# A change to a kernel

A Trainium2 kernel in Tile. Each change is traced through the code before it is run; then its result is given, and at the end why.

## The inputs

From the reference program:

~~~python
D_MODEL = 1024
BATCH = 1
SEQ = 1024
DEPTH = 2
N_META = 16
D_MIX = 1024
FOURIER_HEADS = 4
FOURIER_HEAD_DIM = 64
D_FOURIER = FOURIER_HEADS * FOURIER_HEAD_DIM
POOL_WINDOWS = (2, 4, 8, 16)
N_POOL_GROUPS = 4
POOL_GROUP_DIM = 64
D_POOL = N_POOL_GROUPS * POOL_GROUP_DIM
MLA_HEADS = 4
QK_NOPE_DIM = 128
QK_ROPE_DIM = 64
V_HEAD_DIM = 128
D_ATTN = MLA_HEADS * V_HEAD_DIM
Q_LORA_RANK = 384
KV_LORA_RANK = 256
ROPE_THETA = 10000.0
QUERY_BLOCK = 128
NORM_EPS = 1e-6
IN_SIZES = (D_FOURIER, D_FOURIER, D_POOL, D_POOL, Q_LORA_RANK, KV_LORA_RANK, QK_ROPE_DIM, D_ATTN)
D_IN = 2 * D_FOURIER + 2 * D_POOL + Q_LORA_RANK + KV_LORA_RANK + QK_ROPE_DIM + D_ATTN
kernel_name = "hymba_fnet_pool_mla_encoder"
_drawn_inputs = setup_inputs
def setup_inputs(seed: int = 0) -> dict:
    key = jax.random.key(seed)
    ks = jax.random.split(key, 13)
    f32 = jnp.float32
    nrm = lambda k, shape, fan: jax.random.normal(k, shape, f32) * (fan ** -0.5)
    return {
        "x": jax.random.normal(ks[0], (BATCH, SEQ, D_MODEL), f32),
        "meta_tokens": jax.random.normal(ks[1], (N_META, D_MODEL), f32),
        "norm_w": 1.0 + 0.02 * jax.random.normal(ks[2], (DEPTH, D_MODEL), f32),
        "w_in": nrm(ks[3], (DEPTH, D_MODEL, D_IN), D_MODEL),
        "fourier_w": nrm(ks[4], (DEPTH, FOURIER_HEADS, FOURIER_HEAD_DIM, FOURIER_HEAD_DIM), FOURIER_HEAD_DIM),
        "pool_w": nrm(ks[5], (DEPTH, N_POOL_GROUPS, POOL_GROUP_DIM, POOL_GROUP_DIM), POOL_GROUP_DIM),
        "pool_scale": 1.0 + 0.02 * jax.random.normal(ks[6], (DEPTH, D_POOL), f32),
        "q_norm_w": 1.0 + 0.02 * jax.random.normal(ks[7], (DEPTH, Q_LORA_RANK), f32),
        "w_uq": nrm(ks[8], (DEPTH, Q_LORA_RANK, MLA_HEADS * (QK_NOPE_DIM + QK_ROPE_DIM)), Q_LORA_RANK),
        "kv_norm_w": 1.0 + 0.02 * jax.random.normal(ks[9], (DEPTH, KV_LORA_RANK), f32),
        "w_ukv": nrm(ks[10], (DEPTH, KV_LORA_RANK, MLA_HEADS * (QK_NOPE_DIM + V_HEAD_DIM)), KV_LORA_RANK),
        "w_out": nrm(ks[11], (DEPTH, D_MIX, D_MODEL), D_MIX),
        "final_norm_w": 1.0 + 0.02 * jax.random.normal(ks[12], (D_MODEL,), f32),
    }
def setup_inputs(seed=0):
    import zlib
    import numpy as np
    out = dict(_drawn_inputs(seed))
    spreads = {}
    factors = {'norm_w': 4.224,
     'pool_scale': 7.785,
     'q_norm_w': 8.0,
     'kv_norm_w': 8.0,
     'final_norm_w': 2.888}
    for name, (base, spread) in spreads.items():
        noise = np.random.default_rng([zlib.crc32(name.encode()), seed]).standard_normal(out[name].shape)
        drawn = base * np.exp(spread * noise) if base else spread * noise
        out[name] = __import__('jax').numpy.asarray(drawn.astype(out[name].dtype))
    for name, factor in factors.items():
        out[name] = (out[name] * factor).astype(out[name].dtype)
    return out
~~~

## The kernel

This version passes the check below. Parts that the changes do not touch are left out, as marked.

~~~python
import math
from contextlib import ExitStack
import concourse.bass as bass
import concourse.tile as tile
from concourse import mybir
from concourse.masks import make_identity
from concourse._compat import with_exitstack
F32 = mybir.dt.float32
F32R = mybir.dt.float32r
AF = mybir.ActivationFunctionType
ALU = mybir.AluOpType
AX = mybir.AxisListType
P = 128
L = 1040
META = 16
DEPTH = 2
D = 1024
KC = D // P
HEADS = 4
EPS = 1e-6
SCALE = 192.0 ** -0.5
NF = 262
COL = dict(f=0, fg=256, p=512, pg=768, cq=1024, ckv=1408, kr=1664, ag=1728)
FULL = [(0, 348), (348, 348), (696, 344)]
REAL = [(0, 512), (512, 512)]
V_NORM, V_PS, V_Q, V_KV, V_FIN = 0, 16, 20, 26, 30
NVEC = 38
def fp(ap):
    return ap.bitcast(F32)
@with_exitstack
def hymba_encoder(ctx: ExitStack, tc: tile.TileContext, ht, win, wkr, vecs, fw, pw, wuq, wuk, wuv,
                  wout, cos_t, sin_t, dft_t, feat_t, fix_t, out):
    nc = tc.nc
    ctr = [0]
    def nm(s):
        ctr[0] += 1
        return f"{s}_{ctr[0]}"
    const = ctx.enter_context(tc.tile_pool(name="const", bufs=1))
    sl_pool = ctx.enter_context(tc.tile_pool(name="slabs", bufs=NSLAB))
    w_pool = ctx.enter_context(tc.tile_pool(name="weights", bufs=7))
    k2_pool = ctx.enter_context(tc.tile_pool(name="mid", bufs=NMID))
    sm_pool = ctx.enter_context(tc.tile_pool(name="small", bufs=4))
    psum = ctx.enter_context(tc.tile_pool(name="psum", bufs=6, space=bass.MemoryType.PSUM))
    dram = ctx.enter_context(tc.tile_pool(name="scratch", bufs=1, space=bass.MemoryType.DRAM))
    def slab(name, dt=F32, shape=(P, 1056)):
        return sl_pool.tile(list(shape), dt, tag="slab", name=nm(name))
    def mid(name, shape, dt=F32R):
        return k2_pool.tile(list(shape), dt, tag="mid", name=nm(name))
    def small(name, shape, bufs=4):
        return sm_pool.tile(list(shape), F32, tag=name, name=nm(name), bufs=bufs)
    def bank(tag="mm"):
        return psum.tile([P, 512], F32, tag=tag, name=nm(tag), bufs=NMM if tag == "mm" else 8 - NMM)
    def mm(o, a, b, first, last):
        nc.tensor.matmul(o, a, b, start=first, stop=last)
    def mm3(o, wh, wl, xh, xl, first, last):
        mm(o, wh, xh, first, False)
        mm(o, wh, xl, False, False)
        mm(o, wl, xh, False, last)
    def hilo(hi, lo, src):
        nc.scalar.copy(hi, src)
        nc.vector.tensor_tensor(lo, src, fp(hi), ALU.subtract)
    ident = const.tile([P, P], F32, name="ident")
    make_identity(nc, ident)
    ones = const.tile([P, P], F32R, name="ones")
    nc.gpsimd.memset(fp(ones), 1.0)
    vec = const.tile([P, NVEC], F32, name="vec")
    fix = const.tile([P, 2, 16], F32, name="fix")
    def col(base, i):
        return vec[:, base + i:base + i + 1]
    jobs = []
    for l in range(DEPTH):
        for name in ("ckv", "kr", "p", "pg", "f", "fg", "ag", "cq"):
            if name == "kr":
                for hf in range(2):
                    jobs.append(("kr", wkr[l, :, 4 * hf:4 * hf + 4, :], 4, 64))
                continue
            halves = [(t, hf) for t in range({"ag": 4, "cq": 3}.get(name, 2)) for hf in range(2)]
            if l == 0 and name == "ckv":
                halves = [(0, 0), (1, 0), (0, 1), (1, 1)]
            for t, hf in halves:
                jobs.append(("w", win[l, TILE_OF[name] + t, :, 4 * hf:4 * hf + 4, :], 4, 128))
        for h in range(HEADS):
            jobs.append(("w", wuk[l, h], 2, 128))
        for o in range(KC):
            jobs.append(("w", wout[l, o, :, 0:4, :], 4, 128))
        for t in (4, 5):
            jobs.append(("w", wuq[l, t], 3, 128))
        for k in range(2):
            jobs.append(("w", wuv[l, k].unsqueeze(1), 1, 512))
        for t in range(4):
            jobs.append(("w", wuq[l, t], 3, 128))
        for o in range(KC):
            jobs.append(("pair", wout[l, o, :, 4:8, :], 4, 128))
    raw, split = {}, {}
    pos = [0, 0, 0]
    def w_load(upto):
        while pos[0] < min(upto, len(jobs)):
            kind, src, k, m = jobs[pos[0]]
            t = w_pool.tile([P, k, m], F32, tag="raw", name=nm("wraw"), bufs=3)
            nc.sync.dma_start(t, src)
            raw[pos[0]] = t
            pos[0] += 1
    def w_split(upto):
        while pos[1] < min(upto, len(jobs)):
            i = pos[1]
            kind, src, k, m = jobs[i]
            r = raw.pop(i)
            if kind == "kr":
                t = w_pool.tile([P, k, 2 * m], F32R, tag="whl", name=nm("whl"))
                hilo(t[:, :, 0:m], t[:, :, m:2 * m], r)
                split[i] = (t, None)
            elif kind == "pair":
                t = slab("wp", F32R, (P, 2, k, m))
                hilo(t[:, 0], t[:, 1], r)
                split[i] = (t[:, 0], t[:, 1])
            else:
                hi = w_pool.tile([P, k, m], F32R, tag="whl", name=nm("whi"))
                lo = w_pool.tile([P, k, m], F32R, tag="whl", name=nm("wlo"))
                hilo(hi, lo, r)
                split[i] = (hi, lo)
            pos[1] += 1
    def w_get():
        i = pos[2]
        ahead = i + 1
        while ahead < min(i + 3, len(jobs)) and jobs[ahead][0] != "pair":
            ahead += 1
        w_load(ahead)
        w_split(ahead)
        w_load(ahead + 2)
        pos[2] += 1
        return split.pop(i)
    def inv_rms(ssq, n, count, eps_row=None, alloc=None, mul=1.0):
        alloc = alloc or slab
        v, y, t = alloc("v"), alloc("y"), alloc("nt")
        if n > 512:
            sh, sl = alloc("sh", F32R), alloc("sl", F32R)
            hilo(sh[:, :n], sl[:, :n], ssq[:, :n])
        for c0, m in (FULL if n == L else REAL if n == L - META else [(0, n)]):
            b = bank("t")
            if n > 512:
                mm(b[:, :m], ones, sh[:, c0:c0 + m], True, False)
                mm(b[:, :m], ones, sl[:, c0:c0 + m], False, True)
            else:
                mm(b[:, :m], fp(ones), ssq[:, c0:c0 + m], True, True)
            if eps_row is None:
                nc.vector.tensor_scalar(v[:, c0:c0 + m], b[:, :m], 1.0 / count, EPS, ALU.mult, ALU.add)
            else:
                nc.vector.scalar_tensor_tensor(v[:, c0:c0 + m], b[:, :m], 1.0 / count, eps_row[:, c0:c0 + m],
                                               ALU.mult, ALU.add)
        nc.scalar.activation(y[:, :n], v[:, :n], AF.Abs_reciprocal_sqrt)
        nc.scalar.activation(t[:, :n], y[:, :n], AF.Square)
        nc.vector.scalar_tensor_tensor(t[:, :n], t[:, :n], -0.5 * mul, v[:, :n], ALU.mult, ALU.mult)
        nc.vector.scalar_tensor_tensor(y[:, :n], t[:, :n], 1.5 * mul, y[:, :n], ALU.add, ALU.mult)
        return v, y
    def add_square(acc, x, n):
        q = slab("sq")
        nc.scalar.activation(q[:, :n], x[:, :n], AF.Square)
        if acc is None:
            return q
        nc.vector.tensor_tensor(acc[:, :n], acc[:, :n], q[:, :n], ALU.add)
        return acc
    def norm_in(l, k, hh, hl, h):
        w = col(V_NORM, 8 * l + k)
        nc.scalar.activation(hh, h, AF.Copy, scale=w)
        nc.vector.scalar_tensor_tensor(hl, h, w, fp(hh), ALU.mult, ALU.subtract)
    h1_d = dram.tile([KC, P, L], F32, name="h1_d")
    part_d = [dram.tile([KC, P, L], F32, name=f"part_d{l}") for l in range(DEPTH)]
    gate_d = [dram.tile([HEADS, P, L], F32, name=f"gate_d{l}") for l in range(DEPTH)]
    HH, hs, ssq = [], [], None
    nc.sync.dma_start(vec, vecs)
    w_load(1)
    for k in range(KC):
        h = slab("h")
        for c0, n in (FULL if k == 0 else [(0, L)]):
            nc.sync.dma_start(h[:, c0:c0 + n], ht[k, :, c0:c0 + n])
            if k == 0 and c0 == 0:
                w_load(2)
        hs.append(h)
        if k == 3:
            w_load(3)
    for k in range(KC):
        hh, hl = slab("hh", F32R), slab("hl", F32R)
        for c0, n in (FULL if k == 0 else [(0, L)]):
            norm_in(0, k, hh[:, c0:c0 + n], hl[:, c0:c0 + n], hs[k][:, c0:c0 + n])
        HH.append((hh, hl))
# ... lines 186 to 189 left out
    hs = []
    nc.sync.dma_start(fix, fix_t)
    for l in range(DEPTH):
        off = 0 if l == 0 else META
        NQ = L - off
        CQ = FULL if l == 0 else REAL
        h_src = ht if l == 0 else h1_d
        def in_tile(chunks, o0, evac):
            bs = [bank() for _ in chunks]
            for hf in range(2):
                hi, lo = w_get()
                for (c0, n), b in zip(chunks, bs):
                    for kk in range(4):
                        k = 4 * hf + kk
                        xh = HH[k][0][:, o0 + c0:o0 + c0 + n]
                        xl = HH[k][1][:, o0 + c0:o0 + c0 + n]
                        mm3(b[:, :n], hi[:, kk, :], lo[:, kk, :], xh, xl, k == 0, k == KC - 1)
                if hf == 0:
                    yield
            for (c0, n), b in zip(chunks, bs):
                evac(b[:, :n], c0, n)
        def run(gen):
            for _ in gen:
                pass
        def raw_tile(chunks, o0):
            z = slab("z")
            return z, in_tile(chunks, o0, lambda b, c0, n: nc.scalar.copy(z[:, c0:c0 + n], b))
        def scaled_tile(chunks, o0, shift=0, fn=None):
            z = slab("u")
            def evac(b, c0, n):
                o = z[:, shift + c0:shift + c0 + n]
                nc.vector.tensor_tensor(o, b, R[:, o0 + c0:o0 + c0 + n], ALU.mult)
                if fn is not None:
                    nc.scalar.activation(o, o, fn)
            return z, in_tile(chunks, o0, evac)
        def tile_now(pair):
            run(pair[1])
            return pair[0]
        zk = []
        if l == 0:
            zk = [slab("z"), slab("z")]
            bs = [[bank() for _ in FULL] for _ in range(2)]
            for hf in range(2):
                ws = [w_get(), w_get()]
                for kk in range(4):
                    k = 4 * hf + kk
                    for (hi, lo), bt in zip(ws, bs):
                        for (c0, n), b in zip(FULL, bt):
                            mm3(b[:, :n], hi[:, kk, :], lo[:, kk, :], HH[k][0][:, c0:c0 + n], HH[k][1][:, c0:c0 + n],
                                k == 0, k == KC - 1)
            for z, bt in zip(zk, bs):
                for (c0, n), b in zip(FULL, bt):
                    nc.scalar.copy(z[:, c0:c0 + n], b[:, :n])
            del ws, bs
            vh, R = inv_rms(ssq, L, D)
        else:
            zk.append(tile_now(raw_tile(FULL, 0)))
            vh, R = inv_rms(ssq, L, D)
            zk.append(tile_now(raw_tile(FULL, 0)))
        er = slab("er")
        nc.vector.tensor_scalar(er[:, :L], vh[:, :L], EPS, None, ALU.mult)
        s = add_square(add_square(None, zk[0], L), zk[1], L)
        del vh, ssq
        kz = slab("kz")
        ktmp = slab("ktmp")
        bs = [bank() for _ in FULL]
        for hf in range(2):
            t, _ = w_get()
            for ci, (c0, n) in enumerate(FULL):
                for kk in range(4):
                    k = 4 * hf + kk
                    b = bs[ci]
                    if k == 0:
                        mm(b[:, :n], t[:, kk, :], HH[k][0][:, c0:c0 + n], True, False)
                    mm(b[0:64, :n], t[:, kk, 0:64], HH[k][1][:, c0:c0 + n], False, False)
                    if k > 0:
                        mm(b[:, :n], t[:, kk, :], HH[k][0][:, c0:c0 + n], False, k == KC - 1)
        for (c0, n), b in zip(FULL, bs):
            nc.scalar.copy(ktmp[0:64, c0:c0 + n], b[64:128, :n])
            nc.vector.tensor_tensor(kz[0:64, c0:c0 + n], b[0:64, :n], ktmp[0:64, c0:c0 + n], ALU.add)
        nc.vector.tensor_tensor(kz[0:64, :L], kz[0:64, :L], R[0:64, :L], ALU.mult)
        ka, kb = slab("ka"), slab("kb")
        for i in range(4):
            nc.sync.dma_start(ka[32 * i:32 * i + 32, :L], kz[(i // 2) * 32:(i // 2) * 32 + 32, :L])
            nc.sync.dma_start(kb[32 * i:32 * i + 32, :L], kz[(1 - i // 2) * 32:(1 - i // 2) * 32 + 32, :L])
        cs, sn = slab("cos"), slab("sin")
        nc.sync.dma_start(cs[:, :L], cos_t)
        nc.sync.dma_start(sn[:, :L], sin_t)
        del kz, ktmp
        def normed(z, s, n, count, wbase, er_ap, mul=1.0):
            _, rr = inv_rms(s, n, count, er_ap, mul=mul)
            for i, zz in enumerate(z):
                nc.vector.scalar_tensor_tensor(zz[:, :n], zz[:, :n], col(wbase, i), rr[:, :n], ALU.mult, ALU.mult)
        def parts_of(z, n):
            res = []
            for zz in z:
                hi, lo = slab("ch", F32R), slab("cl", F32R)
                hilo(hi[:, :n], lo[:, :n], zz[:, :n])
                res.append((hi, lo))
            return res
        xp = []
        for j in range(2):
            x = tile_now(scaled_tile(FULL, 0, shift=8))
            nc.gpsimd.memset(x[:, 0:8], 0.0)
            nc.gpsimd.memset(x[:, 8 + L:16 + L], 0.0)
            xp.append(x)
            if j == 0:
                normed(zk, s, L, 256, V_KV + 2 * l, er[:, :L])
                del s
        nc.vector.tensor_tensor(ka[:, :L], ka[:, :L], cs[:, :L], ALU.mult)
        nc.vector.tensor_tensor(kb[:, :L], kb[:, :L], sn[:, :L], ALU.mult)
        nc.vector.tensor_tensor(ka[0:64, :L], ka[0:64, :L], kb[0:64, :L], ALU.subtract)
        nc.vector.tensor_tensor(ka[64:128, :L], ka[64:128, :L], kb[64:128, :L], ALU.add)
        del kb, cs, sn
        def windows(j):
            x = xp[j]
            lev = {}
            t = slab("t2")
            nc.vector.tensor_tensor(t[:, 0:1055], x[:, 0:1055], x[:, 1:1056], ALU.add)
            lev[2] = t
            w = 2
            top = 4 if j == 0 else 16
            n = 1055
            while w < top:
                rows = slice(64, 128) if 2 * w == top else slice(0, 128)
                t2 = slab("tw")
                n -= w
                nc.vector.tensor_tensor(t2[rows, 0:n], t[rows, 0:n], t[rows, w:w + n], ALU.add)
                w *= 2
                lev[w] = t2
                t = t2
            y = slab("yp")
            for half, w in enumerate((2, 4) if j == 0 else (8, 16)):
                r = slice(64 * half, 64 * half + 64)
                o = 8 - w // 2
                s_ = lev[w][r, o:o + L]
                for a, b in ((0, 0), (L - 8, 8)):
                    nc.vector.tensor_tensor(s_[:, a:a + 8], s_[:, a:a + 8], fix[r, j, b:b + 8], ALU.mult)
                nc.vector.scalar_tensor_tensor(y[r, :L], s_, 1.0 / w, x[r, 8:8 + L], ALU.mult, ALU.subtract)
            hi, lo = slab("yph", F32R), slab("ypl", F32R)
            hilo(hi[:, :L], lo[:, :L], y[:, :L])
            return hi, lo
        pwr = mid("pwr", [P, 2, P], F32)
        nc.sync.dma_start(pwr, pw[l].rearrange("j p c -> p j c"))
        pwh, pwl = mid("pwh", [P, 2, P]), mid("pwl", [P, 2, P])
        hilo(pwh, pwl, pwr)
        MIX = [None] * 4
        def split_mix(i, m):
            hi, lo = slab("mh", F32R), slab("ml", F32R)
            hilo(hi[:, :NQ], lo[:, :NQ], m[:, :NQ])
            MIX[i] = (hi, lo)
        def pool_mix(j):
            m = slab("pm")
            hi, lo = yp[j]
            for c0, n in CQ:
                b = bank()
                mm3(b[:, :n], pwh[:, j, :], pwl[:, j, :], hi[:, off + c0:off + c0 + n], lo[:, off + c0:off + c0 + n],
                    True, True)
                nc.vector.scalar_tensor_tensor(m[:, c0:c0 + n], b[:, :n], col(V_PS, 2 * l + j), PG[j][:, c0:c0 + n],
                                               ALU.mult, ALU.mult)
            split_mix(2 + j, m)
            yp[j] = PG[j] = None
        FH = []
        def fold(j):
            x = Fs[j]
            fe, fo = slab("fe"), slab("fo")
            nc.vector.tensor_tensor(fe[:, 1:521], x[:, 1:521], x[:, 1039:519:-1], ALU.add)
            nc.vector.tensor_tensor(fe[:, 0:1], x[:, 0:1], x[:, 0:1], ALU.add)
            nc.vector.tensor_tensor(fo[:, 1:521], x[:, 1:521], x[:, 1039:519:-1], ALU.subtract)
            nc.vector.memset(fo[:, 0:1], 0.0)
            a = slab("fa", shape=(P, 4, 264))
            for i, (src, op) in enumerate(((fe, ALU.add), (fe, ALU.subtract), (fo, ALU.subtract), (fo, ALU.add))):
                nc.vector.tensor_tensor(a[:, i, 0:261], src[:, 0:261], src[:, 520:259:-1], op)
            hi, lo = slab("fah", F32R, (P, 4, 264)), slab("fal", F32R, (P, 4, 264))
            hilo(hi[:, :, 0:261], lo[:, :, 0:261], a[:, :, 0:261])
            FH.append((hi, lo))
        yp, PG = [], []
        PG.append(tile_now(scaled_tile(CQ, off, fn=AF.Silu)))
        yp.append(windows(0))
        PG.append(tile_now(scaled_tile(CQ, off, fn=AF.Silu)))
        Fs = [tile_now(scaled_tile(FULL, 0))]
        yp.append(windows(1))
        del xp, x
        pool_mix(0)
        Fs.append(tile_now(scaled_tile(FULL, 0)))
        FG = [tile_now(scaled_tile(CQ, off, fn=AF.Silu))]
        pool_mix(1)
        del PG, yp
        fold(0)
        fold(1)
        del Fs
        fwr = mid("fwr", [P, 2, P], F32)
        nc.sync.dma_start(fwr, fw[l].rearrange("j p c -> p j c"))
        feat = mid("feat", [P, 2, P], F32)
        nc.sync.dma_start(feat, feat_t)
        mc = slab("mc", F32R, (P, 2, 4, P))
        b = bank("t")
        for part in range(2):
            for j in range(2):
                nc.tensor.matmul(b[:, (2 * part + j) * P:(2 * part + j + 1) * P], feat[:, part, :], fwr[:, j, :],
                                 start=True, stop=True)
        hilo(mc[:, 0], mc[:, 1], b.rearrange("p (a c) -> p a c", a=4))
        del fwr, feat
        FG.append(tile_now(scaled_tile(CQ, off, fn=AF.Silu)))
        Y = [slab("y0"), slab("y1")]
        def dft_z(ty):
            tabs, zs = [], []
            for c in range(3):
                t = mid("dt", [87, 2, NF])
                nc.gpsimd.dma_start(t, dft_t[ty, c])
                tabs.append(t)
            for c in range(3):
                b = bank("t")
                for j in range(2):
                    r = slice(87 * c, 87 * c + 87)
                    ah, al = FH[j][0][:, ty, r], FH[j][1][:, ty, r]
                    mi = 2 * (ty // 2) + j
                    mm3(b[0:87, j * P:(j + 1) * P], ah, al, mc[:, 0, mi, :], mc[:, 1, mi, :], True, True)
                z = mid("zt", [87, 2, 256])
                hilo(z[:, 0, :], z[:, 1, :], b[0:87, 0:256])
                zs.append(z)
            return tabs, zs
        def dft_y(ty, tz, cc):
            tabs, zs = tz
            odd = ty % 2
            for j in range(2):
                b = bank()
                for c in range(3):
                    zh, zl = zs[c][:, 0, j * P:(j + 1) * P], zs[c][:, 1, j * P:(j + 1) * P]
                    mm3(b[:, :NF], zh, zl, tabs[c][:, 0, :], tabs[c][:, 1, :], c == 0, c == 2)
                if ty < 2:
                    t = mid("sb", [P, NF], F32)
                    nc.scalar.copy(t, b[:, :NF])
                    cc.append(t)
                    continue
                y = Y[j]
                if odd:
                    nc.vector.tensor_tensor(y[:, 1:520:2], cc[j][:, 0:260], b[:, 0:260], ALU.subtract)
                    nc.vector.tensor_tensor(y[:, 1039:520:-2], cc[j][:, 0:260], b[:, 0:260], ALU.add)
                else:
                    nc.vector.tensor_tensor(y[:, 0:521:2], cc[j][:, 0:261], b[:, 0:261], ALU.subtract)
                    nc.vector.tensor_tensor(y[:, 1038:521:-2], cc[j][:, 1:260], b[:, 1:260], ALU.add)
        tz, cc = None, []
        seq = (0, 2, 1, 3)
        for t in range(HEADS):
            g, gen = scaled_tile(CQ, off, fn=AF.Silu)
            tz = dft_z(seq[t])
            next(gen)
            dft_y(seq[t], tz, cc)
            if seq[t] > 1:
                cc = []
            tz = None
            run(gen)
            nc.sync.dma_start(gate_d[l][t, :, :NQ], g[:, :NQ])
            del g, gen
        del FH, mc, R
        for j in range(2):
            nc.vector.tensor_tensor(FG[j][:, :NQ], FG[j][:, :NQ], Y[j][:, off:off + NQ], ALU.mult)
            split_mix(j, FG[j])
        del FG, Y
        zq, s = [], None
        for t in range(3):
            z = tile_now(raw_tile(CQ, off))
            s = add_square(s, z, NQ)
            zq.append(z)
            if t == 0:
                CK = parts_of(zk, L)
                del zk
            if t == 1:
                KRH, KRL = slab("krh", F32R), slab("krl", F32R)
                hilo(KRH[:, :L], KRL[:, :L], ka[:, :L])
                del ka
        del HH, z
        def nope(src, kc, chunks, name):
            hi, lo = slab(name + "h", F32R), slab(name + "l", F32R)
            wh, wl = w_get()
            for c0, n in chunks:
                b = bank()
                for k in range(kc):
                    mm3(b[:, :n], wh[:, k, :], wl[:, k, :], src[k][0][:, c0:c0 + n], src[k][1][:, c0:c0 + n],
                        k == 0, k == kc - 1)
                hilo(hi[:, c0:c0 + n], lo[:, c0:c0 + n], b[:, :n])
            return hi, lo
        KN = [nope(CK, 2, FULL, "kn") for _ in range(HEADS)]
        for o in range(KC):
            h = slab("hres")
            nc.sync.dma_start(h[:, :NQ], h_src[o, :, off:off + NQ])
            wh, wl = w_get()
            for c0, n in CQ:
                b = bank()
                for k in range(4):
                    mm3(b[:, :n], wh[:, k, :], wl[:, k, :], MIX[k][0][:, c0:c0 + n], MIX[k][1][:, c0:c0 + n],
                        k == 0, k == 3)
                nc.vector.tensor_tensor(h[:, c0:c0 + n], h[:, c0:c0 + n], b[:, :n], ALU.add)
            nc.sync.dma_start(part_d[l][o, :, :NQ], h[:, :NQ])
            del h
            if o == 0:
                normed(zq, s, NQ, 384, V_Q + 3 * l, er[:, off:off + NQ], SCALE)
                del s, er
            if o == 3:
                CQN = parts_of(zq, NQ)
                del zq
        del MIX
        cs, sn = slab("cos"), slab("sin")
        nc.sync.dma_start(cs[:, :NQ], cos_t[:, off:off + NQ])
        nc.sync.dma_start(sn[:, :NQ], sin_t[:, off:off + NQ])
        q1, q2 = slab("q1"), slab("q2")
        ta, tb = slab("ta"), slab("tb")
        w1, w2 = w_get(), w_get()
        for c0, n in CQ:
            r = slice(c0, c0 + n)
            b1, b2 = bank(), bank()
            for b, (wh, wl) in ((b1, w1), (b2, w2)):
                for k in range(3):
                    mm3(b[:, :n], wh[:, k, :], wl[:, k, :], CQN[k][0][:, r], CQN[k][1][:, r], k == 0, k == 2)
            nc.vector.tensor_tensor(q1[:, r], b1[:, :n], cs[:, r], ALU.mult)
            nc.vector.tensor_tensor(tb[:, r], b1[:, :n], sn[:, r], ALU.mult)
            nc.vector.tensor_tensor(ta[:, r], b2[:, :n], sn[:, r], ALU.mult)
            nc.vector.tensor_tensor(q2[:, r], b2[:, :n], cs[:, r], ALU.mult)
        nc.vector.tensor_tensor(q1[:, :NQ], q1[:, :NQ], ta[:, :NQ], ALU.subtract)
        nc.vector.tensor_tensor(q2[:, :NQ], q2[:, :NQ], tb[:, :NQ], ALU.add)
        del ta, tb, cs, sn
        parts = []
        for q in (q1, q2):
            hi, lo = slab("qrh", F32R), slab("qrl", F32R)
            hilo(hi[:, :NQ], lo[:, :NQ], q[:, :NQ])
            parts += [hi, lo]
        del q1, q2, q, hi, lo
        QR = []
        for h in range(HEADS):
            t = slab("qr", F32R)
            for i, src in enumerate(parts):
                nc.sync.dma_start(fp(t[32 * i:32 * i + 32, :NQ]), fp(src[32 * h:32 * h + 32, :NQ]))
            QR.append(t)
        del parts, src, t
        crh = const.tile([P, 2, 80], F32R, name=nm("crh"), tag="crh")
        crl = const.tile([P, 2, 80], F32R, name=nm("crl"), tag="crl")
        for i, t in enumerate((crh, crl)):
            nc.gpsimd.memset(fp(t), 0.0)
            for k in range(2):
                for r in (0, 32, 64):
                    nc.vector.tensor_copy(t[:, k, r:r + 16], fp(CK[k][i][:, 1024:1040]))
        wv = [w_get() for _ in range(2)]
        VV = []
        vr = const.tile([80, 512], F32R, name=nm("vr"), tag="vr")
        for c in range(9):
            b = bank()
            m = 80 if c == 8 else P
            for k in range(2):
                if c == 8:
                    xh, xl = crh[:, k, :], crl[:, k, :]
                else:
                    xh, xl = CK[k][0][:, c * P:(c + 1) * P], CK[k][1][:, c * P:(c + 1) * P]
                mm3(b[0:m, :], xh, xl, wv[k][0][:, 0, :], wv[k][1][:, 0, :], k == 0, k == 1)
            if c == 8:
                nc.scalar.copy(vr, b[0:80, :])
                nc.vector.tensor_tensor(vr[64:80, :], b[64:80, :], fp(vr[64:80, :]), ALU.subtract)
            else:
                v = slab("v", F32R, (P, 2, 512))
                hilo(v[:, 0, :], v[:, 1, :], b)
                VV.append(v)
        del CK, wv
        QN = [nope(CQN, 3, CQ, "qn") for _ in range(2)]
        groups = [(h, g, [256 * g, 256 * g + P]) for h in range(HEADS) for g in range(4)]
        def scores(h, c):
            qs = slice(c, c + P)
            (qh, ql), (kh, kl) = QN[h], KN[h]
            mx = small("mx", [P, 4])
            bs = []
            for i, (c0, n) in enumerate(FULL):
                ks = slice(c0, c0 + n)
                o = bank()[:, :n]
                mm(o, qh[:, qs], kh[:, ks], True, False)
                mm(o, qh[:, qs], kl[:, ks], False, False)
                mm(o, ql[:, qs], kh[:, ks], False, False)
                mm(o, QR[h][:, qs], KRH[:, ks], False, False)
                mm(o, QR[h][:, qs], KRL[:, ks], False, True)
                nc.vector.tensor_reduce(mx[:, i:i + 1], o, AX.X, ALU.max)
                bs.append(o)
            nc.vector.tensor_reduce(mx[:, 3:4], mx[:, 0:3], AX.X, ALU.max, negate=True)
            return P, mx, bs
        def scores_rest():
            q3h, q3l = mid("q3h", [P, 5, 64]), mid("q3l", [P, 4, 64])
            nc.gpsimd.memset(fp(q3h), 0.0)
            nc.gpsimd.memset(fp(q3l), 0.0)
            for h in range(HEADS):
                r = slice(16 * h, 16 * h + 16)
                nc.gpsimd.tensor_copy(q3h[:, h, r], fp(QN[h][0][:, 1024:1040]))
                nc.gpsimd.tensor_copy(q3l[:, h, r], fp(QN[h][1][:, 1024:1040]))
                nc.gpsimd.tensor_copy(q3h[:, 4, r], fp(QR[h][:, 1024:1040]))
            mx = small("mx", [P, 4])
            bs = []
            for i, (c0, n) in enumerate(FULL):
                ks = slice(c0, c0 + n)
                o = bank()[0:64, :n]
                for h in range(HEADS):
                    mm3(o, q3h[:, h, :], q3l[:, h, :], KN[h][0][:, ks], KN[h][1][:, ks], h == 0, False)
                mm(o, q3h[:, 4, :], KRH[:, ks], False, False)
                mm(o, q3h[:, 4, :], KRL[:, ks], False, True)
                nc.vector.tensor_reduce(mx[0:64, i:i + 1], o, AX.X, ALU.max)
                bs.append(o)
            nc.vector.tensor_reduce(mx[0:64, 3:4], mx[0:64, 0:3], AX.X, ALU.max, negate=True)
            return 64, mx, bs
        def transposes_rest(p):
            t3 = sm_pool.tile([P, 2, 8, 64], F32R, tag="t3", name=nm("t3"), bufs=1)
            r3 = sm_pool.tile([16, 2, 64], F32R, tag="r3", name=nm("r3"), bufs=1)
            b = bank("t")
            bv = b.rearrange("p (a c) -> p a c", a=8)
            for kc in range(8):
                nc.tensor.transpose(bv[:, kc, :], p[0:64, kc * P:(kc + 1) * P], ident[0:64, 0:64])
            hilo(t3[:, 0], t3[:, 1], bv)
            b = bank("t")
            nc.tensor.transpose(b[0:16, 0:64], p[0:64, 1024:1040], ident[0:64, 0:64])
            hilo(r3[:, 0, :], r3[:, 1, :], b[0:16, 0:64])
            return t3, r3
        def soft(sc, eng=None):
            m, mx, bs = sc
            p = slab("p")
            sums = small("sums", [P, 4])
            for i, (c0, n) in enumerate(FULL):
                nc.scalar.activation(p[0:m, c0:c0 + n], bs[i], AF.Exp, bias=mx[0:m, 3:4],
                                     accum_out=sums[0:m, i:i + 1])
            nc.vector.tensor_reduce(sums[0:m, 3:4], sums[0:m, 0:3], AX.X, ALU.add)
            nc.vector.reciprocal(sums[0:m, 3:4], sums[0:m, 3:4])
            if eng is nc.scalar:
# ... lines 615 to 620 left out
        def transposes(grp, which):
# ... lines 622 to 624 left out
            for kp in which:
                b = bank("t")
                if kp == 4:
                    for t in range(2):
                        nc.tensor.transpose(b[0:16, t * P:(t + 1) * P], ps[t][:, 1024:1040], ident)
                    pr = sm_pool.tile([80, 272], F32R, tag="pr", name=nm("pr"), bufs=2)
# ... lines 631 to 669 left out
        CO = [(0, 256), (256, 256), (512, 264), (776, 264)] if l == 0 else [(256 * i, 256) for i in range(4)]
        last = l + 1 == DEPTH
        HN, ssn = [], None
        def out_mm(ci, o):
            c0, n = CO[ci]
            b = bank()
            for k in range(4):
                mm3(b[:, :n], WP[o][0][:, k, :], WP[o][1][:, k, :], mixa[k][0][:, c0:c0 + n],
                    mixa[k][1][:, c0:c0 + n], k == 0, k == 3)
            return b
        def out_load(ci, q):
            c0, n = CO[ci]
            t = slab("hq", shape=(P, 4, 264))
            nc.sync.dma_start(t[:, :, :n], part_d[l][4 * q:4 * q + 4, :, c0:c0 + n].rearrange("o p n -> p o n"))
            return t
# ... lines 685 to 702 left out
        def final_rms(ci):
            c0, n = CO[ci]
            return inv_rms(ssn[:, c0:c0 + n], n, D, alloc=lambda s_, dt=F32: mid(s_, [P, 272], dt))[1]
        def final_out(ci, ts, r):
            c0, n = CO[ci]
            for o in range(KC):
                h = ts[o // 4][:, o % 4, :n]
                eng = nc.gpsimd if o == 3 or o == 5 else nc.vector
                eng.tensor_tensor(h, h, r[:, :n], ALU.mult)
                if o % 2 == 1:
                    nc.sync.dma_start(out[o - 1:o + 1, :, c0:c0 + n].rearrange("o p n -> p o n"),
                                      ts[o // 4][:, o % 4 - 1:o % 4 + 1, :n])
        prev, pend, rest = None, None, None
        for gi, (h, g, tiles) in enumerate(groups):
# ... lines 717 to 787 left out
NSLAB = 36
NMID = 10
NMM = 6
TILE_OF = dict(f=0, fg=2, p=4, pg=6, cq=8, ckv=11, ag=13)
def _tables():
    import numpy as np
    def parts(x):
        hi = x.astype(np.float32)
        def r12(v):
            m, e = np.frexp(v)
            return np.ldexp(np.rint(m * 4096.0) / 4096.0, e)
        hi = r12(x)
        lo = r12(x - hi)
        return hi.astype(np.float32), lo.astype(np.float32)
    inv = np.float32(1.0) / (10000.0 ** (np.arange(0, 64, 2) / 64)).astype(np.float32)
    ang = (np.arange(L, dtype=np.float32)[:, None] * inv[None, :]).astype(np.float64)
    cos_t = np.tile(np.cos(ang).astype(np.float32).T, (4, 1))
    sin_t = np.tile(np.sin(ang).astype(np.float32).T, (4, 1))
# ... lines 806 to 830 left out
    return dict(cos_t=cos_t, sin_t=sin_t, dft_t=dft, feat_t=feat, fix_t=fix)
# ... lines 832 to 839 left out
    for name, c0 in starts.items():
# ... lines 841 to 843 left out
    def cols(v):
        return v.reshape(-1, P).T
# ... lines 846 to 862 left out
    wout = w_out.reshape(DEPTH, KC, P, KC, P).transpose(0, 3, 2, 1, 4)
    return dict(ht=ht, win=win, wkr=wkr, vecs=vecs, fw=fw, pw=pw, wuq=wuq, wuk=wuk, wuv=wuv, wout=wout, **_tables())
_INS = ["ht", "win", "wkr", "vecs", "fw", "pw", "wuq", "wuk", "wuv", "wout", "cos_t", "sin_t", "dft_t", "feat_t",
        "fix_t"]
def kernel(**inputs):
# ... lines 868 to 873 left out
    for name in _INS:
        a = np.ascontiguousarray(lay[name])
        arrays[f"in_{name}"] = a
        args.append(nc.dram_tensor(f"in_{name}", a.shape, mybir.dt.from_np(a.dtype), kind="ExternalInput").ap())
    args.append(nc.dram_tensor("out_0", (KC, P, L - META), F32, kind="ExternalOutput").ap())
# ... lines 879 to 884 left out
~~~

## The check

Each version is built for the chip and then run in the instruction-level simulator with its race detector on. The run must end, and the outputs must be finite and agree with the reference within bounds. A version can fail by a data race, a semaphore race, a deadlock, NaN or inf, wrong values, a read of memory that it has not written, or a refusal by the build. The simulator fills memory that was never written with NaN and refuses most reads of bytes that still belong to an earlier tile. Tile gives a tile its slot at its first write; tiles of one tag take their slots in the order in which the code first writes them, while other ready work may be reordered; a deadlock over slots is found when the kernel is built. The race detector takes semaphore waits and drains, with what follows from them, as order. Queue order serves between TensorE's matmuls and transposes, except in the row-tile case below; on another engine it does not order a compute instruction's write after an earlier compute instruction's read, whatever the distance. It also counts as data races, when nothing orders them, two engines on one PSUM bank and 32-partition quadrant, reads included; two matmuls from different row tiles of one tiling mode into one bank and quadrant; and two Pool instructions in which different Q7 cores both read or both write the same 16 partitions, the cores being counted from each operand's start partition. A wait on an engine's compute instruction covers its earlier compute instructions. Most reads of SBUF or PSUM bytes last written under another tensor's name are refused, padding included.

## Change 1, to the kernel above

~~~diff
--- before.py
+++ after.py
@@ -81,8 +81,6 @@
                 jobs.append(("w", win[l, TILE_OF[name] + t, :, 4 * hf:4 * hf + 4, :], 4, 128))
         for h in range(HEADS):
             jobs.append(("w", wuk[l, h], 2, 128))
-        for o in range(KC):
-            jobs.append(("w", wout[l, o, :, 0:4, :], 4, 128))
         for t in (4, 5):
             jobs.append(("w", wuq[l, t], 3, 128))
         for k in range(2):
@@ -334,10 +332,6 @@
         pwh, pwl = mid("pwh", [P, 2, P]), mid("pwl", [P, 2, P])
         hilo(pwh, pwl, pwr)
         MIX = [None] * 4
-        def split_mix(i, m):
-            hi, lo = slab("mh", F32R), slab("ml", F32R)
-            hilo(hi[:, :NQ], lo[:, :NQ], m[:, :NQ])
-            MIX[i] = (hi, lo)
         def pool_mix(j):
             m = slab("pm")
             hi, lo = yp[j]
@@ -347,7 +341,7 @@
                     True, True)
                 nc.vector.scalar_tensor_tensor(m[:, c0:c0 + n], b[:, :n], col(V_PS, 2 * l + j), PG[j][:, c0:c0 + n],
                                                ALU.mult, ALU.mult)
-            split_mix(2 + j, m)
+            MIX[2 + j] = m
             yp[j] = PG[j] = None
         FH = []
         def fold(j):
@@ -445,7 +439,7 @@
         del FH, mc, R
         for j in range(2):
             nc.vector.tensor_tensor(FG[j][:, :NQ], FG[j][:, :NQ], Y[j][:, off:off + NQ], ALU.mult)
-            split_mix(j, FG[j])
+            MIX[j] = FG[j]
         del FG, Y
         zq, s = [], None
         for t in range(3):
@@ -471,25 +465,100 @@
                 hilo(hi[:, c0:c0 + n], lo[:, c0:c0 + n], b[:, :n])
             return hi, lo
         KN = [nope(CK, 2, FULL, "kn") for _ in range(HEADS)]
-        for o in range(KC):
-            h = slab("hres")
-            nc.sync.dma_start(h[:, :NQ], h_src[o, :, off:off + NQ])
-            wh, wl = w_get()
-            for c0, n in CQ:
-                b = bank()
-                for k in range(4):
-                    mm3(b[:, :n], wh[:, k, :], wl[:, k, :], MIX[k][0][:, c0:c0 + n], MIX[k][1][:, c0:c0 + n],
-                        k == 0, k == 3)
-                nc.vector.tensor_tensor(h[:, c0:c0 + n], h[:, c0:c0 + n], b[:, :n], ALU.add)
-            nc.sync.dma_start(part_d[l][o, :, :NQ], h[:, :NQ])
-            del h
-            if o == 0:
-                normed(zq, s, NQ, 384, V_Q + 3 * l, er[:, off:off + NQ], SCALE)
-                del s, er
-            if o == 3:
+        H = NQ // 2
+        HC = [(0, 260), (260, 260)] if l == 0 else [(0, 512)]
+        XO = {n_: [None, None] for n_ in ("B11", "B21", "B22", "T1", "T2", "T3", "T4")}
+        def x_split(name, k, src):
+            t = slab("xo", F32R)
+            hilo(t[:, 0:H], t[:, H:2 * H], src)
+            XO[name][k] = t
+        for k in range(2):
+            x_split("B21", k, MIX[2 + k][:, 0:H])
+            x_split("B22", k, MIX[2 + k][:, H:NQ])
+        for k in range(2):
+            b11, b12 = MIX[k][:, 0:H], MIX[k][:, H:NQ]
+            b21, b22 = MIX[2 + k][:, 0:H], MIX[2 + k][:, H:NQ]
+            x_split("B11", k, b11)
+            nc.gpsimd.tensor_tensor(b11, b12, b11, ALU.subtract)
+            nc.gpsimd.tensor_tensor(b12, b22, b12, ALU.subtract)
+            nc.gpsimd.tensor_tensor(b22, b22, b11, ALU.subtract)
+            nc.gpsimd.tensor_tensor(b21, b21, b22, ALU.subtract)
+            x_split("T1", k, b11)
+            x_split("T2", k, b22)
+            x_split("T3", k, b12)
+            x_split("T4", k, b21)
+        del MIX, b11, b12, b21, b22
+        def out_weights(i):
+            ra, rb = [w_pool.tile([P, 4, P], F32, tag="raw", name=nm("wraw"), bufs=3) for _ in range(2)]
+            nc.sync.dma_start(ra, wout[l, 2 * i, :, 0:4, :])
+            nc.sync.dma_start(rb, wout[l, 2 * i + 1, :, 0:4, :])
+            s12, s34 = mid("ws", [P, 4, P], F32), mid("ws", [P, 4, P], F32)
+            nc.gpsimd.tensor_tensor(s12[:, 0:2], rb[:, 0:2], rb[:, 2:4], ALU.add)
+            nc.gpsimd.tensor_tensor(s12[:, 2:4], s12[:, 0:2], ra[:, 0:2], ALU.subtract)
+            nc.gpsimd.tensor_tensor(s34[:, 0:2], ra[:, 0:2], rb[:, 0:2], ALU.subtract)
+            nc.gpsimd.tensor_tensor(s34[:, 2:4], ra[:, 2:4], s12[:, 2:4], ALU.subtract)
+            wa = [w_pool.tile([P, 4, P], F32R, tag="whl", name=nm("whl")) for _ in range(2)]
+            wb = [w_pool.tile([P, 2, P], F32R, tag="whl", name=nm("whl")) for _ in range(2)]
+            w12 = [mid("wsh", [P, 4, P]) for _ in range(2)]
+            w34 = [mid("wsh", [P, 4, P]) for _ in range(2)]
+            hilo(wa[0], wa[1], ra)
+            hilo(w12[0], w12[1], s12)
+            hilo(w34[0], w34[1], s34)
+            hilo(wb[0], wb[1], rb[:, 2:4])
+            return dict(A11=(wa, 0), A12=(wa, 2), A22=(wb, 0), S1=(w12, 0), S2=(w12, 2), S3=(w34, 0), S4=(w34, 2))
+        def product(w, wn, xn, bs, first):
+            (hi, lo), o0 = w[wn]
+            for (c0, n), b in zip(HC, bs):
+                for k in range(2):
+                    x = XO[xn][k]
+                    mm3(b[:, :n], hi[:, o0 + k, :], lo[:, o0 + k, :], x[:, c0:c0 + n], x[:, H + c0:H + c0 + n],
+                        first and k == 0, k == 1)
+        def banks():
+            return [bank() for _ in HC]
+        def each(bs, fn):
+            for (c0, n), b in zip(HC, bs):
+                fn(c0, n, b[:, :n])
+        def add_bank(dst, src, o0):
+            return lambda c0, n, b: nc.vector.tensor_tensor(dst[:, o0 + c0:o0 + c0 + n], src[:, c0:c0 + n], b, ALU.add)
+        def out_first(i, w):
+            ha, hb = slab("hres"), slab("hres")
+            for j, h in enumerate((ha, hb)):
+                nc.sync.dma_start(h[:, :NQ], h_src[2 * i + j, :, off:off + NQ])
+            u = slab("u2")
+            ba = banks()
+            product(w, "A11", "B11", ba, True)
+            each(ba, lambda c0, n, b: nc.scalar.copy(u[:, c0:c0 + n], b))
+            bb = banks()
+            product(w, "S2", "T2", bb, True)
+            each(bb, add_bank(u, u, 0))
+            nc.gpsimd.tensor_tensor(ha[:, H:NQ], ha[:, H:NQ], u[:, 0:H], ALU.add)
+            product(w, "A12", "B21", ba, False)
+            each(ba, add_bank(ha, ha, 0))
+            bc = banks()
+            product(w, "S3", "T3", bc, True)
+            each(bc, add_bank(u, u, H))
+            nc.gpsimd.tensor_tensor(hb[:, 0:H], hb[:, 0:H], u[:, H:NQ], ALU.add)
+            nc.gpsimd.tensor_tensor(hb[:, H:NQ], hb[:, H:NQ], u[:, H:NQ], ALU.add)
+            bd = banks()
+            product(w, "S1", "T1", bd, True)
+            each(bd, add_bank(hb, hb[:, H:NQ], H))
+            product(w, "A22", "T4", bc, True)
+            each(bc, add_bank(hb, hb, 0))
+            product(w, "S4", "B22", bd, False)
+            each(bd, add_bank(ha, ha[:, H:NQ], H))
+            for j, h in enumerate((ha, hb)):
+                nc.sync.dma_start(part_d[l][2 * i + j, :, :NQ], h[:, :NQ])
+        normed(zq, s, NQ, 384, V_Q + 3 * l, er[:, off:off + NQ], SCALE)
+        del s, er
+        wo = out_weights(0)
+        for i in range(KC // 2):
+            cur = wo
+            wo = out_weights(i + 1) if i < 3 else None
+            out_first(i, cur)
+            if i == 1:
                 CQN = parts_of(zq, NQ)
                 del zq
-        del MIX
+        del XO, wo, cur
         cs, sn = slab("cos"), slab("sin")
         nc.sync.dma_start(cs[:, :NQ], cos_t[:, off:off + NQ])
         nc.sync.dma_start(sn[:, :NQ], sin_t[:, off:off + NQ])
~~~

### Trace

1. The diff, hunk by hunk.
 - Jobs list: the eight `wout[l, o, :, 0:4, :]` jobs per layer leave the prefetch stream (tags "raw" and "whl").
 - `split_mix` is removed; `pool_mix` and the `FG` loop store F32 slabs directly in `MIX`.
 - The residual loop is replaced. `x_split` writes "slab" tiles. Gpsimd forms differences in `MIX`. `out_weights` takes "raw" (2), "mid" (6) and "whl" (4) tiles and issues its own DMAs. `product` and `out_first` use "mm" banks, slabs and `part_d`.
 - `normed` moves ahead of the loop, and `CQN` is made at `i == 1`.

2. Algebra of the operands. In `x_split` order, `b11 = b12 - b11` gives T1 = B12-B11, and `b12 = b22 - b12` gives T3 = B22-B12. `b22 = b22 - b11` gives T2 = B22-T1, and `b21 = b21 - b22` gives B21-T2, the negative of the usual T4. B21, B22 and B11 are split before they are overwritten. The weights are S1 = A21+A22, S2 = S1-A11, S3 = A11-A21 and S4 = A12-S2. These match a seven-product scheme with one sign moved.

3. Algebra of the sums, for `i = 0`.
 - `u[:, 0:H]` holds P1, then P1+S2T2.
 - `ha[:, H:NQ]` receives that sum; `ba` goes on to P1+A12B21 and enters `ha[:, 0:H]`.
 - `u[:, H:NQ]` adds S3T3 and goes into both halves of `hb`.
 - S1T1 enters `hb`'s right half, and A22T4 its left half.
 - `bd` then holds S1T1+S4B22 and enters `ha`'s right half.
 
 All four blocks come out right: C21 = U3+A22(B21-T2), where the changed sign makes an addition correct.

4. Are the reopened accumulations sound? `product(w, "A12", "B21", ba, False)` starts with `start=False` after an earlier `stop=True`. The Trainium skill's PSUM page says last_mm has no observable effect and that written bits stay set until the next first_mm on that bank. Each chunk has its own bank (260 columns at layer 0, 512 at layer 1), so P1 stays and is added to. For `bc`, `first=True` overwrites after its evacuation. On the chip the values hold.

5. Bank slots, tag "mm", 6 slots. At layer 0, `HC` has two chunks, so `ba`, `bb`, `bc` and `bd` ask for eight banks. By the first write of `bd`, all accessors of `ba` and `bb` have been issued, so four slots come free with no dependence on `bd`. Python names still alive do not keep banks: at layer 0, `bt` and the key section's `bs` keep six names alive and later banks are still obtained in the passing kernel. No cycle arises here.

6. Operand legality. Gpsimd operates on SBUF slabs, raw tiles and mid tiles only. In `out_first`, PSUM is read by Vector and Scalar through `add_bank` and `copy`, with one PSUM input per Vector instruction. `x_split` uses 2H = 1040 of 1056 columns at layer 0 and 1024 at layer 1. Matmul reads `[0:H]` and `[H:2H]`, both written by `hilo`.

7. Raw slots, tag "raw", `bufs=3`: what is outstanding when `out_weights(0)` begins? Let W be the job index of `wuk[l, 0]`. With the wout jobs gone, W+4 and W+5 are wuq tiles 4 and 5, and W+6 and W+7 are the two wuv jobs. The last `nope` for KN calls `w_get` with i = W+3. None of W+4 to W+7 is "pair", so `ahead` = W+6. `w_split(ahead)` splits through W+5. `w_load(ahead + 2)` loads through W+7. Thus W+6 and W+7 sit unsplit in two of three raw slots.

8. Who frees those two? Their only readers are the `hilo` calls in `w_split`. The next `w_get` is `w1, w2 = w_get(), w_get()`, after the whole output loop. At i = W+4 it splits W+6, and at i = W+5 it splits W+7. So in program order both slots remain taken throughout all four `out_weights` calls.

9. The first trip of `out_weights(0)`. `nc.sync.dma_start(ra, ...)` is `ra`'s first write and takes the third raw slot. `nc.sync.dma_start(rb, ...)` needs a fourth. Could `ra` be released first? No: `nc.gpsimd.tensor_tensor(s34[:, 0:2], ra[:, 0:2], rb[:, 0:2], ALU.subtract)` reads both, and `s12[:, 2:4]` reads `ra` after `s12[:, 0:2]`, which is made from `rb`. `ra` cannot end before `rb` is loaded.

10. Could reordering move the split of W+6 forward? That split first writes "whl" tiles. Tiles of one tag are first written in code order, and `wa` and `wb` of `out_weights(0)` precede it. `hilo(wb[0], wb[1], rb[:, 2:4])` needs `rb`. The cycle is therefore closed: `rb` waits for a raw slot, that slot waits for the wuv split, the split waits for `wb`, and `wb` waits for `rb`.

11. "whl" slots, counted independently, `bufs=7`. After the last KN `nope`, W+4 and W+5 hold hi and lo each: four tiles, read only by the q1/q2 matmuls. `out_weights(0)` asks for `wa` (2) and `wb` (2), making eight against seven. The q matmuls write "mm" banks, whose first writes follow those of `out_first`; `out_first(0)` itself needs `wb`. This is a shortage, not a cycle: `wa` ends with products A11 and A12, which do not need `wb`. Moreover `wo = out_weights(i + 1)` precedes `out_first(i, cur)`, adding four more tiles while the first four are still needed.

12. Do the old numbers show the count is right? Previously W+4 onward were wout jobs consumed by `w_get` itself. At most three jobs were split (6 of 7 whl) and two were raw ahead (2 of 3), so each next call could split the oldest raw first. The new code takes both tags outside that stream, while `w_get` keeps its lookahead. The discrepancy is real.

13. Mid slots: one call takes two "ws" and four "wsh", six of 10, and the next call's six must partly wait for `out_first(0)`, traced later. `ws` tiles can be released after their `hilo` calls, so eight "wsh" tiles plus two "ws" fit 10 at best. This place adds no certain failure and is not needed for the verdict.

14. Weighing. The algebra, bank slots and operands hold up. The raw cycle in the first layer is met at the first `rb` DMA on every permitted order. It is a wait on slots, which the build detects before any value or race could be observed. The forecast is a deadlock over slots.

Verdict before the run: it deadlocks (chance of passing: 4 in 100).

### Result

The version deadlocked.

~~~text
DeadlockException: Deadlock detected!
Tile pr_671_3989 (needed by I-3990, InstMemset from kernel.py::700) is waiting for a slot of tag 'pr' of pool 'small' (bufs=2); all of that tag's slots are held by pr_605_3641, pr_635_3779.
Tile crh_1592_8978 (needed by I-8980, InstMemset from kernel.py::597) is waiting for a slot of tag 'crh' of pool 'const' (bufs=1); all of that tag's slots are held by crh_517_3202.
Tile crl_1593_8979 (needed by I-8987, InstMemset from kernel.py::597) is waiting for a slot of tag 'crl' of pool 'const' (bufs=1); all of that tag's slots are held by crl_518_3203.
Tile wraw_394_2501 (needed by I-2503, InstDMACopy from kernel.py::494) is waiting for a slot of tag 'raw' of pool 'weights' (bufs=3); all of that tag's slots are held by wraw_359_2360, wraw_367_2395, wraw_393_2500.
If the tiles on a line above must be live at the same time, raise bufs= for their tag or give some of them another tag.
  line 948, in kernel: with tile.TileContext(nc, schedule_with_timeline_sim=True) as tc:
~~~

## Why change 1 failed

Another version passed the same check. Against the failing version (the hunks that bear on the fault; 2 others are left out):

~~~diff
--- before.py
+++ after.py
@@ -81,6 +81,8 @@
                 jobs.append(("w", win[l, TILE_OF[name] + t, :, 4 * hf:4 * hf + 4, :], 4, 128))
         for h in range(HEADS):
             jobs.append(("w", wuk[l, h], 2, 128))
+        for i in range(KC // 2):
+            jobs.append(("seven", (wout[l, 2 * i, :, 0:4, :], wout[l, 2 * i + 1, :, 0:4, :]), 4, 128))
         for t in (4, 5):
             jobs.append(("w", wuq[l, t], 3, 128))
         for k in range(2):
@@ -94,10 +96,27 @@
     def w_load(upto):
         while pos[0] < min(upto, len(jobs)):
             kind, src, k, m = jobs[pos[0]]
-            t = w_pool.tile([P, k, m], F32, tag="raw", name=nm("wraw"), bufs=3)
-            nc.sync.dma_start(t, src)
-            raw[pos[0]] = t
+            ts = []
+            for sr in (src if kind == "seven" else (src,)):
+                ts.append(w_pool.tile([P, k, m], F32, tag="raw", name=nm("wraw"), bufs=3))
+                nc.sync.dma_start(ts[-1], sr)
+            raw[pos[0]] = ts if kind == "seven" else ts[0]
             pos[0] += 1
+    def seven_weights(ra, rb):
+        s12, s34 = mid("ws", [P, 4, P], F32), mid("ws", [P, 4, P], F32)
+        nc.gpsimd.tensor_tensor(s12[:, 0:2], rb[:, 0:2], rb[:, 2:4], ALU.add)
+        nc.gpsimd.tensor_tensor(s12[:, 2:4], s12[:, 0:2], ra[:, 0:2], ALU.subtract)
+        nc.gpsimd.tensor_tensor(s34[:, 0:2], ra[:, 0:2], rb[:, 0:2], ALU.subtract)
+        nc.gpsimd.tensor_tensor(s34[:, 2:4], ra[:, 2:4], s12[:, 2:4], ALU.subtract)
+        wa = [w_pool.tile([P, 4, P], F32R, tag="whl", name=nm("whl")) for _ in range(2)]
+        w12 = [mid("wsh", [P, 4, P]) for _ in range(2)]
+        wb = [w_pool.tile([P, 2, P], F32R, tag="whl", name=nm("whl")) for _ in range(2)]
+        w34 = [mid("wsh", [P, 4, P]) for _ in range(2)]
+        hilo(wa[0], wa[1], ra)
+        hilo(w12[0], w12[1], s12)
+        hilo(wb[0], wb[1], rb[:, 2:4])
+        hilo(w34[0], w34[1], s34)
+        return dict(A11=(wa, 0), A12=(wa, 2), A22=(wb, 0), S1=(w12, 0), S2=(w12, 2), S3=(w34, 0), S4=(w34, 2))
     def w_split(upto):
         while pos[1] < min(upto, len(jobs)):
             i = pos[1]
@@ -107,6 +126,8 @@
                 t = w_pool.tile([P, k, 2 * m], F32R, tag="whl", name=nm("whl"))
                 hilo(t[:, :, 0:m], t[:, :, m:2 * m], r)
                 split[i] = (t, None)
+            elif kind == "seven":
+                split[i] = seven_weights(*r)
             elif kind == "pair":
                 t = slab("wp", F32R, (P, 2, k, m))
                 hilo(t[:, 0], t[:, 1], r)
@@ -122,6 +143,8 @@
         ahead = i + 1
         while ahead < min(i + 3, len(jobs)) and jobs[ahead][0] != "pair":
             ahead += 1
+            if "seven" in (jobs[i][0], jobs[ahead - 1][0]):
+                break
         w_load(ahead)
         w_split(ahead)
         w_load(ahead + 2)
@@ -488,31 +513,15 @@
             x_split("T3", k, b12)
             x_split("T4", k, b21)
         del MIX, b11, b12, b21, b22
-        def out_weights(i):
-            ra, rb = [w_pool.tile([P, 4, P], F32, tag="raw", name=nm("wraw"), bufs=3) for _ in range(2)]
-            nc.sync.dma_start(ra, wout[l, 2 * i, :, 0:4, :])
-            nc.sync.dma_start(rb, wout[l, 2 * i + 1, :, 0:4, :])
-            s12, s34 = mid("ws", [P, 4, P], F32), mid("ws", [P, 4, P], F32)
-            nc.gpsimd.tensor_tensor(s12[:, 0:2], rb[:, 0:2], rb[:, 2:4], ALU.add)
-            nc.gpsimd.tensor_tensor(s12[:, 2:4], s12[:, 0:2], ra[:, 0:2], ALU.subtract)
-            nc.gpsimd.tensor_tensor(s34[:, 0:2], ra[:, 0:2], rb[:, 0:2], ALU.subtract)
-            nc.gpsimd.tensor_tensor(s34[:, 2:4], ra[:, 2:4], s12[:, 2:4], ALU.subtract)
-            wa = [w_pool.tile([P, 4, P], F32R, tag="whl", name=nm("whl")) for _ in range(2)]
-            wb = [w_pool.tile([P, 2, P], F32R, tag="whl", name=nm("whl")) for _ in range(2)]
-            w12 = [mid("wsh", [P, 4, P]) for _ in range(2)]
-            w34 = [mid("wsh", [P, 4, P]) for _ in range(2)]
-            hilo(wa[0], wa[1], ra)
-            hilo(w12[0], w12[1], s12)
-            hilo(w34[0], w34[1], s34)
-            hilo(wb[0], wb[1], rb[:, 2:4])
-            return dict(A11=(wa, 0), A12=(wa, 2), A22=(wb, 0), S1=(w12, 0), S2=(w12, 2), S3=(w34, 0), S4=(w34, 2))
         def product(w, wn, xn, bs, first):
             (hi, lo), o0 = w[wn]
             for (c0, n), b in zip(HC, bs):
                 for k in range(2):
-                    x = XO[xn][k]
-                    mm3(b[:, :n], hi[:, o0 + k, :], lo[:, o0 + k, :], x[:, c0:c0 + n], x[:, H + c0:H + c0 + n],
-                        first and k == 0, k == 1)
+                    xh, xl = XO[xn][k][:, c0:c0 + n], XO[xn][k][:, H + c0:H + c0 + n]
+                    mm3(b[:, :n], hi[:, o0 + k, :], lo[:, o0 + k, :], xh, xl, first and k == 0, k == 1, not first)
+                    del xh, xl
+            if w is w_last:
+                XO[xn] = None
         def banks():
             return [bank() for _ in HC]
         def each(bs, fn):
@@ -548,17 +557,13 @@
             each(bd, add_bank(ha, ha[:, H:NQ], H))
             for j, h in enumerate((ha, hb)):
                 nc.sync.dma_start(part_d[l][2 * i + j, :, :NQ], h[:, :NQ])
-        normed(zq, s, NQ, 384, V_Q + 3 * l, er[:, off:off + NQ], SCALE)
-        del s, er
-        wo = out_weights(0)
         for i in range(KC // 2):
-            cur = wo
-            wo = out_weights(i + 1) if i < 3 else None
+            cur = w_get()
+            w_last = cur if i == 3 else None
             out_first(i, cur)
-            if i == 1:
-                CQN = parts_of(zq, NQ)
-                del zq
-        del XO, wo, cur
+        del XO, cur, w_last
+        CQN = parts_of(zq, NQ)
+        del zq
         cs, sn = slab("cos"), slab("sin")
         nc.sync.dma_start(cs[:, :NQ], cos_t[:, off:off + NQ])
         nc.sync.dma_start(sn[:, :NQ], sin_t[:, off:off + NQ])
~~~

Tile's slot rule as the task states it decides the case: a tile takes its slot at its first write, and tiles of one tag are first written in code order. The last two `nope` calls for `KN` each call `w_get`, whose `w_load(ahead + 2)` loads one `wuv` job each time. Their split comes only at `w1, w2 = w_get(), w_get()`, after the output loop. They are the holders `wraw_359_2360` and `wraw_367_2395`: `nm` counts eight names per `nope` call, the distance from 359 to 367, and the 25 names from there to `ra`'s 393 are three banks, 14 `x_split` slabs and eight in `inv_rms`. `out_weights(0)` loads `ra` (`wraw_393_2500`), the third of `bufs=3`; `rb` (`wraw_394_2501`) gets none, and I-2503, a DMA copy, waits. `ra` cannot end first, because `s34[:, 0:2]` reads `ra` with `rb`. Nor can a `wuv` split go earlier: its "whl" tiles come after `wb`, and `wb` needs `rb`. The circle is closed. The `pr`, `crh` and `crl` lines wait on tiles whose release lies behind it (likely).

The repair makes the pairs "seven" jobs placed before the `wuq` and `wuv` jobs. `w_load` and `w_split` then take and free raw slots in one order, and the `break` in `w_get` limits the lookahead. The private loads in `out_weights` go. This removes the cycle and does not merely silence the check.

On a chip. The build stops while the instructions are being ordered, so no program exists and nothing reaches a chip.

The trace in hindsight. The forecast was right. Steps 7 to 10 decided it: two raw slots held by unsplit `wuv` jobs, `ra` in the third, `rb` without one; the message shows exactly three holders and `rb`'s DMA waiting.

Step 13 is false in "the next call's six must partly wait for `out_first(0)`": 6 + 6 is 12 against 10, and the two missing slots come from the first call's two "ws" tiles, freed by `hilo`.

Step 11's "whl" count (4 + 4 against 7) agrees with the code but was not run to; the message has no "whl" line. In the passing version the `wuq` jobs are split after the seven jobs. Step 5 inferred bank release from the passing kernel. The result does not test steps 2 to 4.

To carry over. When loads are moved out of a prefetch stream but keep its pool tags, count the slots the stream's lookahead still holds at that point, and check whether their readers come later in code order than the new tiles.
